# A change to a kernel

A Trainium2 kernel in raw Bass. Each change is traced through the code before it is run; then its result is given, and at the end why.

## The inputs

From the reference program:

~~~python
D_MODEL = 1024
BATCH = 1
SEQ = 128
DEPTH = 1
DEC_BATCH = 1
DEC_SEQ = 512
PAST_LEN = 128
GRID_W = 64
BRANCH_WIDTH = 512
N_BRANCH = 3
A_DK = 128
A_DV = 128
A_HEADS = BRANCH_WIDTH // A_DV
A_CHUNK = 16
B_WIDTH = BRANCH_WIDTH
HY_BANDS = 16
HY_EMB = 1 + 2 * HY_BANDS
HY_FFN = 64
C_HEAD_DIM = 64
C_HEADS = BRANCH_WIDTH // C_HEAD_DIM
C_WIDTH = BRANCH_WIDTH
C_DECAY_LORA = 64
C_AAA_LORA = 64
C_GATE_LORA = 128
A_COLS = 3 * A_HEADS * A_DK + A_HEADS * A_DV + BRANCH_WIDTH
B_COLS = 3 * B_WIDTH
C_COLS = 3 * C_WIDTH + 2 * C_DECAY_LORA + 2 * C_AAA_LORA + C_GATE_LORA
IN_COLS = A_COLS + B_COLS + C_COLS + N_BRANCH * D_MODEL
P_HEADS = 8
P_NKEYS = 128
P_EXPERTS = P_NKEYS * P_NKEYS
P_TOPK = 16
P_KEY_DIM = 128
P_BLOCK = 128
EPS = 1e-6
RWKV_GN_EPS = 64e-5
kernel_name = 'hybrid_flow_prefix_trunk_step'
~~~

The reference program's inputs, by name, type and shape:

~~~text
x_prompt: float32 [1, 128, 1024]
x_sample: float32 [1, 512, 1024]
state_hgrn: float32 [1, 1, 2, 4, 128, 128]
state_rwkv: float32 [1, 1, 2, 8, 64, 64]
c: float32 [1, 1024]
c_ctx: float32 [1024]
w_ada: float32 [1, 1024, 6144]
b_ada: float32 [1, 6144]
norm1: float32 [1, 1024]
norm2: float32 [1, 1024]
w_in: float32 [1, 1024, 9088]
hgrn_lb_logits: float32 [2, 1, 512]
hgrn_norm: float32 [1, 128]
hy_conv_w: float32 [1, 3, 1536]
hy_conv_b: float32 [1, 1536]
hy_w1: float32 [1, 33, 64]
hy_b1: float32 [1, 64]
hy_freq1: float32 [1, 64]
hy_w2: float32 [1, 64, 64]
hy_b2: float32 [1, 64]
hy_freq2: float32 [1, 64]
hy_w3: float32 [1, 64, 1024]
hy_delta: float32 [1, 512]
hy_bias: float32 [1, 512]
rw_mu: float32 [1, 1920]
rw_w0: float32 [1, 2, 512]
rw_w2: float32 [1, 2, 64, 512]
rw_a0: float32 [1, 2, 512]
rw_a2: float32 [1, 2, 64, 512]
rw_g2: float32 [1, 128, 512]
rw_kk: float32 [1, 512]
rw_ka: float32 [1, 512]
rw_rk: float32 [1, 8, 64]
rw_ln_g: float32 [1, 512]
rw_ln_b: float32 [1, 512]
w_branch: float32 [1, 3, 512, 1024]
w_out: float32 [1, 1024, 1024]
p_wq: float32 [1, 1024, 1024]
p_key1: float32 [1, 128, 64]
p_key2: float32 [1, 128, 64]
p_u: float32 [1, 16384, 1024]
p_v: float32 [1, 16384, 1024]
final_norm: float32 [1024]
~~~

## The kernel

This version passes the check below. Parts that the changes do not touch are left out, as marked.

~~~python
import math
from contextlib import ExitStack
import numpy as np
import concourse.bass as bass
from concourse import mybir
F32 = mybir.dt.float32
I32 = mybir.dt.int32
U32 = mybir.dt.uint32
ALU = mybir.AluOpType
ACT = mybir.ActivationFunctionType
AX = mybir.AxisListType.X
P = 128
D = 1024
KD = D // P
LP, LS = 128, 512
T = LP + LS
# ... lines 17 to 24 left out
HD = 64
# ... lines 26 to 30 left out
HEADS_P, NKEYS, TOPK = 8, 128, 16
# ... lines 32 to 57 left out
    return K.nc.scalar.activation(out, x, ACT.Ln, scale=scale, bias=K.eps[:, col:col + 1])
def rsqrt_exp(K, out):
    return K.nc.scalar.activation(out, out, ACT.Exp, scale=-0.5)
# ... lines 61 to 77 left out
class Modulation:
    CW, PER = 512, 4
    def __init__(self, nc, ctx, K, A, name, chunks, bufs, ps=None):
        self.nc, self.K, self.A, self.chunks, self.bufs = nc, K, A, chunks, bufs
# ... lines 82 to 109 left out
    def take(self, act, i):
        act.wait_ge(self.used, i + 1)
        self.nc.scalar.activation(self.rows[:, i], self.ps_r[:], ACT.Copy).then_inc(self.row_taken, 1)
# ... lines 113 to 120 left out
        K, n = self.K, self.PER * 2
# ... lines 122 to 128 left out
        K = self.K
# ... lines 130 to 134 left out
class ModulationByHalves:
    def __init__(self, nc, ctx, K, A, name, chunks):
        self.nc, self.K, self.A, self.chunks = nc, K, A, chunks
# ... lines 138 to 166 left out
    def take(self, act, i):
# ... lines 168 to 170 left out
        self.nc.scalar.activation(self.rows[:], self.ps_r, ACT.Copy).then_inc(self.row_taken, 1)
# ... lines 172 to 175 left out
        K, m = self.K, 4 * self.chunks[i]
# ... lines 177 to 182 left out
        K = self.K
# ... lines 184 to 189 left out
class Projection:
    RING, BANKS = 4, 2
    def __init__(self, nc, ctx, K, A, name, tiles, array="w_in", ring=None, ps=None):
        self.array = array
        self.nc, self.K, self.A, self.tiles = nc, K, A, tiles
# ... lines 195 to 203 left out
    def load(self, sp, i):
        if i >= self.RING:
            sp.wait_ge(self.proj_done, i - self.RING + 1)
        sp.dma_start(self.w[:, i % self.RING], self.A[self.array][self.tiles[i]]).then_inc(
# ... lines 208 to 228 left out
def hgrn_stage(nc, K, A):
    with ExitStack() as ctx:
        def sb(name, shape):
            return ctx.enter_context(nc.sbuf_tensor("hg_" + name, shape, F32))
# ... lines 233 to 238 left out
        with ExitStack() as pctx:
# ... lines 240 to 252 left out
            with nc.Block() as block:
# ... lines 254 to 292 left out
                def _(act):
# ... lines 294 to 316 left out
                    for i in range(NT):
                        act.wait_ge(pr.proj_done, i + 1)
                        if i < 4:
                            dst, fn = qT[:, i], ACT.Silu
                        elif i < 12:
                            dst, fn = fT[:, i - 4], ACT.Sigmoid
                        else:
                            dst, fn = gT[:, i - 12], ACT.Silu
                        nc.scalar.activation(halves(dst), pr.out(i), fn).then_inc(pr.proj_taken, 1)
# ... lines 326 to 368 left out
        S = sb("S", [P, 3, DK])
# ... lines 370 to 388 left out
        with nc.Block() as block:
# ... lines 390 to 412 left out
            def _(act):
                def take_hyena(n):
                    i, c = n // 2, n % 2
                    act.wait_ge(hy_mm, n + 1)
                    nc.scalar.activation(hyena_raw(K, i)[:, c * HALF:(c + 1) * HALF], ps_y[:, 0:HALF],
                                         ACT.Copy).then_inc(hy_taken, 1)
                for g in range(8):
# ... lines 420 to 433 left out
                    nc.scalar.activation(khat[:, g % 2], ps_t[:, 0:T].rearrange("p (c t) -> p c t", t=P),
                                         ACT.Copy).then_inc(khat_ready, 1)
# ... lines 436 to 527 left out
            def _(dve):
# ... lines 529 to 532 left out
                def prepare(g):
# ... lines 534 to 545 left out
                    def sums():
# ... lines 547 to 649 left out
def hyena_stage(nc, K, A):
    with ExitStack() as ctx:
        def sb(name, shape):
            return ctx.enter_context(nc.sbuf_tensor("hy_" + name, shape, F32))
# ... lines 654 to 665 left out
        with ExitStack() as c1:
            def tb(name, shape):
                return c1.enter_context(nc.sbuf_tensor("hy_" + name, shape, F32))
# ... lines 669 to 692 left out
            with nc.Block() as block:
# ... lines 694 to 705 left out
                def _(pe):
# ... lines 707 to 747 left out
                    for q, chunks in enumerate(SEQ_OF):
# ... lines 749 to 756 left out
                        last.then_inc(sums, 1)
                @block.scalar
                def _(act):
                    y = K.yT[0]
                    def pad(n):
# ... lines 762 to 773 left out
                        nc.scalar.activation(R[:, b, 2 + HALF:2 + T], o[:, 1], ACT.Copy).then_inc(
# ... lines 775 to 789 left out
                    def take_z(c):
                        act.wait_ge(zt_done, c + 1)
                        nc.scalar.activation(z_tok[:, c], ps_t[:, c % 2], ACT.Copy).then_inc(zt_taken, 1)
# ... lines 793 to 833 left out
                def _(dve):
# ... lines 835 to 859 left out
                    def head(h):
# ... lines 861 to 904 left out
                    dve.wait_ge(sums, 2)
# ... lines 906 to 919 left out
        with ExitStack() as c1:
# ... lines 921 to 925 left out
            with nc.Block() as block:
# ... lines 927 to 972 left out
                def _(act):
                    act.wait_ge(k_mm, 1)
                    nc.scalar.activation(G[:, 0], ps_k[:, 0], ACT.Copy).then_inc(k_copied, 1)
                    act.wait_ge(z_mm, 1)
                    nc.scalar.activation(Z[:, 0], ps_z[:, 0], ACT.Copy).then_inc(z_copied, 1)
                    for f in range(2):
# ... lines 979 to 981 left out
                        nc.scalar.activation(odd_k[:], ps_k[:, 1], ACT.Copy).then_inc(k_copied, 1)
# ... lines 983 to 985 left out
                        nc.scalar.activation(odd_z[:], ps_z[:, 1], ACT.Copy).then_inc(z_copied, 1)
# ... lines 987 to 1040 left out
MERGE_ORDER = [(m, b) for m in range(KD) for b in range(3)]
GATES = [G_TILE0 + KD * b + m for m, b in MERGE_ORDER]
class Uses:
# ... lines 1044 to 1047 left out
        self.owner, self.value, self.index = [], [], {}
        self.count = {"v": 0, "s": 0}
    def add(self, key, owner):
        self.index[key] = len(self.owner)
# ... lines 1052 to 1063 left out
    def wait_mm(self, eng, key):
        eng.wait_ge(self.mm_done, self.index[key] + 1)
    def read(self, ins, key):
        ins.then_inc(self.sems[self.owner[self.index[key]]], 1)
def rwkv_stage(nc, K, A, x3, h_tok, keys):
    with ExitStack() as ctx:
        def sb(name, shape):
            return ctx.enter_context(nc.sbuf_tensor("rw_" + name, shape, F32))
# ... lines 1072 to 1091 left out
        gate = gates_ctx.enter_context(nc.sbuf_tensor("rw_gate", [P, T], F32))
# ... lines 1093 to 1101 left out
        def gate_store(sp, i):
            sp.wait_ge(gate_taken, i + 1)
            sp.dma_start(A["gate_scratch"][i], gate[:]).then_inc(gate_out, 16)
        def take_gate(act, i):
# ... lines 1106 to 1108 left out
            nc.scalar.activation(halves(gate[:]), gate_ps[:, :, 0:HALF], ACT.Copy).then_inc(gate_taken, 1)
# ... lines 1110 to 1122 left out
        with ExitStack() as c1:
# ... lines 1124 to 1128 left out
            with nc.Block() as block:
                @block.sync
                def _(sp):
                    for i in range(C_TILES):
                        pr.load(sp, i)
                        if i == 3:
                            for b in range(2):
                                sp.dma_start(A["y_scratch"][b], K.yT[b][:]).then_inc(y_out, 16)
# ... lines 1137 to 1147 left out
                def _(act):
                    act.wait_ge(zeroed, 1)
                    for i in range(C_TILES):
# ... lines 1151 to 1158 left out
                        nc.scalar.activation(gp[:, b, 1 + r0:9, 1:1 + GRID_W],
                                             o[:, 1].rearrange("p (r c) -> p r c", c=GRID_W),
                                             ACT.Copy).then_inc(pr.proj_taken, 1)
# ... lines 1162 to 1165 left out
                def _(dve):
# ... lines 1167 to 1169 left out
                    for i in range(C_TILES):
                        dve.wait_ge(pr.proj_taken, i + 1)
                        b = i % 2
                        dst = (rT, kT, vT)[i // 4][:, i % 4] if i < 12 else lo[:, i - 12]
# ... lines 1174 to 1188 left out
        with ExitStack() as c1:
# ... lines 1190 to 1194 left out
            with nc.Block() as block:
# ... lines 1196 to 1218 left out
                def _(act):
# ... lines 1220 to 1228 left out
                    for c in range(NCH):
                        act.wait_ge(v_done, c + 1)
                        nc.scalar.activation(v_tok[:, c], ps_t[:, c % 2], ACT.Copy).then_inc(v_taken, 1)
# ... lines 1232 to 1242 left out
        with ExitStack() as c1:
            def wb(name, shape):
                return c1.enter_context(nc.sbuf_tensor("rw_" + name, shape, F32))
# ... lines 1246 to 1256 left out
            own = [K.yT[b][:].rearrange("p k t -> p (k t)").rearrange("p (n h c t) -> p n h c t", n=4, h=2, c=NCH)
# ... lines 1258 to 1311 left out
            with nc.Block() as block:
# ... lines 1313 to 1512 left out
                def _(act):
# ... lines 1514 to 1544 left out
                    for w in range(8):
                        take((w, "bt"), b_tok[:])
                        take((w, "kt"), kd_tok[:])
                        for name, owner, hh in STEPS:
                            if owner != "s":
                                continue
                            dst = {"U2": U2, "D4": D4, "T": D_}.get(name)
                            if dst is None:
                                dst = U2 if name[0] == "Y" else D2
# ... lines 1554 to 1582 left out
                def _(dve):
# ... lines 1584 to 1590 left out
                    def sums(w):
# ... lines 1592 to 1702 left out
        with ExitStack() as c1:
            def mb(name, shape):
                return c1.enter_context(nc.sbuf_tensor("mg_" + name, shape, F32))
            RINGW, UNITS = 6, 5
# ... lines 1707 to 1709 left out
            sig, part, rstd = mb("gate", [P, 3 * KD, P]), mb("part", [P, 4, P]), mb("rstd", [P, P])
# ... lines 1711 to 1714 left out
            w_in = [sem(f"mw_in{i}") for i in range(RINGW)]
            y_in = [sem(f"y_in{b}") for b in range(2)]
            gn = {x: sem("gn_" + x) for x in ("mean", "cent", "sq", "var", "log", "root", "rk", "bon", "bond", "gmm", "norm")}
            (g2_in, sig_in, x_in, rest_in, gated, br_mm, br_taken, summed, out_mm, out_taken, sq_done, sum_done,
             log_done, root_done, scaled, shifted, tok_mm, q_mm) = (sem("mg_" + x) for x in (
                 "g2_in", "sig_in", "x_in", "rest_in", "gated", "br_mm", "br_taken", "summed", "out_mm",
                 "out_taken", "sq_done", "sum_done", "log_done", "root_done", "scaled", "shifted", "tok_mm", "q_mm"))
            wpair = lambda n: w[:, n % RINGW].rearrange("p (a k) n -> p a k n", a=2)
# ... lines 1723 to 1731 left out
            with nc.Block() as block:
                @block.sync
                def _(sp):
                    def weights(n):
                        if n >= RINGW:
                            f = n - RINGW
                            if f < PAIRS:
                                sp.wait_ge(br_mm, f // 2 + 1)
                            elif f < PAIRS + KD:
                                sp.wait_ge(out_mm, f - PAIRS + 1)
                            else:
                                sp.wait_ge(q_mm, f - PAIRS - KD + 1)
                        if n < PAIRS:
                            i = 3 * (2 * (n % 4)) + n // 4
                            ins = sp.dma_start(wpair(n), A["w_branch"][i:i + 4:3].rearrange("a p k n -> p a k n"))
                        elif n < PAIRS + KD:
                            ins = sp.dma_start(w[:, n % RINGW], A["w_out"][n - PAIRS])
                        else:
                            ins = sp.dma_start(w[:, n % RINGW], A["p_wq"][n - PAIRS - KD])
                        ins.then_inc(w_in[n % RINGW], 16)
                    sp.dma_start(K.yT[0][:, :, 0:LP], A["y_scratch"][0][:, :, 0:LP]).then_inc(y_in[0], 16)
# ... lines 1753 to 1755 left out
                    sp.dma_start(sig[:], A["gate_scratch"][:, :, 0:P].rearrange("g p t -> p g t")).then_inc(sig_in, 16)
                    weights(2)
                    sp.dma_start(K.yT[1][:, :, 0:LP], A["y_scratch"][1][:, :, 0:LP]).then_inc(y_in[1], 16)
                    for n in range(3, PAIRS + 2 * KD):
# ... lines 1760 to 1763 left out
                        elif m in (0, 2):
                            sp.dma_start(K.yT[m // 2][:, :, LP:T], A["y_scratch"][m // 2][:, :, LP:T]).then_inc(rest_in, 16)
                        elif m == 4:
                            sp.dma_start(keys[:], A["p_keys"]).then_inc(rest_in, 16)
                        elif 5 <= m < 9:
                            sp.dma_start(K.early_gate[:, m - 5], A["gate_scratch"][m - 5][:, LP:T]).then_inc(rest_in, 16)
# ... lines 1770 to 1775 left out
                def _(pe):
                    def weights(n):
                        pe.wait_ge(w_in[n % RINGW], 16 * (n // RINGW + 1))
# ... lines 1779 to 1803 left out
                    def branch(q):
# ... lines 1805 to 1817 left out
                        last.then_inc(br_mm, 1)
                    def out(half):
                        pe.wait_ge(summed, 6)
                        for m in range(4 * half, 4 * half + 4):
# ... lines 1822 to 1826 left out
                            last.then_inc(out_mm, 1)
# ... lines 1828 to 1832 left out
                    def tokens():
                        pe.wait_ge(shifted, KD)
                        for k in range(KD):
                            last = nc.tensor.transpose(ps[:, TOK + k // 4, (k % 4) * P:(k % 4 + 1) * P], h[:, k], K.ident)
                        last.then_inc(tok_mm, 1)
                    def query(hd):
                        weights(PAIRS + KD + hd)
                        for k in range(KD):
                            last = nc.tensor.matmul(ps[:, OUT + hd // 4, (hd % 4) * P:(hd % 4 + 1) * P],
                                                    w[:, (PAIRS + KD + hd) % RINGW, k], h[:, k],
                                                    start=(k == 0), stop=(k == KD - 1))
                        last.then_inc(q_mm, 1)
# ... lines 1845 to 1848 left out
                    branch(0)
                    branch(1)
                    mean(1)
                    branch(2)
                    bonus(1)
                    var(1)
                    branch(3)
                    gmm(1)
                    branch(4)
                    mean(2)
                    branch(5)
# ... lines 1860 to 1870 left out
                    tokens()
# ... lines 1872 to 1882 left out
                def _(act):
# ... lines 1884 to 1919 left out
                    for k in range(KD):
                        act.wait_ge(scaled, k + 1)
                        nc.scalar.activation(h[:, k], h[:, k], ACT.Identity,
                                             bias=K.mod[:, 3 * KD + k, 0:1]).then_inc(shifted, 1)
                    square(4)
                    act.wait_ge(tok_mm, 1)
                    nc.scalar.activation(h_tok[:].rearrange("p (a n) -> p a n", a=2), ps[:, TOK:TOK + 2], ACT.Copy)
                    log(4)
                    exp(4)
                    for b in range(2):
                        act.wait_ge(q_mm, 4 * b + 4)
                        nc.scalar.activation(K.yT[b][:, :, 0:P], ps[:, OUT + b].rearrange("p (h t) -> p h t", t=P), ACT.Copy)
                @block.vector
                def _(dve):
                    link = lambda ins: K.dve.link(dve, ins)
                    def keys_of(u):
                        for j in (range(4) if u == 0 else [u - 1]):
                            t = slice(0, LP) if u == 0 else slice(LP, T)
# ... lines 1938 to 1947 left out
                    def finish(u):
                        dve.wait_ge(gn["root"], u + 1)
                        link(nc.vector.tensor_tensor(of(y, u), of(y, u), root_of(u), ALU.mult))
                        for j in (range(4) if u == 0 else [u - 1]):
                            t = slice(0, LP) if u == 0 else slice(LP, T)
# ... lines 1953 to 1959 left out
                    def branch(q):
                        b, m = q // 2, slice(4 * (q % 2), 4 * (q % 2) + 4)
                        dve.wait_ge(br_mm, q + 1)
                        dve.wait_ge(gated, b + 1)
                        if b == 0:
                            nc.vector.tensor_tensor(merged[:, m], bank(BRANCH + q % 2, 0), sig_of[:, m, b],
                                                    ALU.mult).then_inc(br_taken, 1)
                            dve.sem_inc(summed, 1)
                        else:
                            dve.wait_ge(summed, q)
                            nc.vector.tensor_tensor(part[:], bank(BRANCH + q % 2, 0), sig_of[:, m, b],
                                                    ALU.mult).then_inc(br_taken, 1)
                            dve.wait_ge(br_taken, q + 1)
                            nc.vector.tensor_tensor(merged[:, m], merged[:, m], part[:], ALU.add).then_inc(summed, 1)
                    def outputs(half):
                        dve.wait_ge(out_mm, 4 * half + 4)
# ... lines 1976 to 1987 left out
                    branch(0)
                    branch(1)
                    centre(1)
                    branch(2)
                    add_bonus(1)
                    branch(3)
                    finish(1)
                    branch(4)
                    centre(2)
                    branch(5)
# ... lines 1998 to 2002 left out
                    outputs(1)
                    dve.wait_ge(root_done, 1)
                    for k in range(KD):
                        nc.vector.scalar_tensor_tensor(out=h[:, k], in0=x3[:, k, 0:P], scalar=K.gain[:, 1, k, 0:1],
                                                       in1=rstd[:], op0=ALU.mult, op1=ALU.mult).then_inc(scaled, 1)
                    finish(3)
                    centre(4)
# ... lines 2010 to 2017 stand in the diff
PER = RING // BATCH
def peer_stage(nc, K, A, x3, h_tok0, keys):
    with ExitStack() as ctx:
        def sb(name, shape, dt=F32):
            return ctx.enter_context(nc.sbuf_tensor("pr_" + name, shape, dt))
        def sem(name):
            return K.sem("pr_" + name)
# ... lines 2025 to 2034 left out
        pick = sb("pick", [P, 2, HEADS_P, TOPK])
        zsum = sb("zsum", [P, HEADS_P])
        gate = sb("gate", [P, 3, HEADS_P, TOPK])
        experts = sb("experts", [P, 3, SLOTS], I32)
        now = sb("now", [P, 2, RING], I32)
        rows = sb("rows", [P, RING, 2, D])
        dot8, act8, weight = (sb(x, [P, RING]) for x in ("dot8", "act8", "weight"))
# ... lines 2042 to 2048 stand in the diff
        y_tok = sb("y_tok", [P, D])
        h_tok1 = part[:].rearrange("p a t -> p (a t)")
        rstd = sb("rstd", [P, GW])
        q_s = K.Y[:].rearrange("p b k t -> p (b k) t")[:, 0:KD]
        sq = q_s
        h_tok = [h_tok0[:], h_tok1]
        ps_s = ctx.enter_context(nc.psum_tensor("pr_pss", [P, 2, HEADS_P, NKEYS], F32))
        ps_y = ctx.enter_context(nc.psum_tensor("pr_psy", [P, 2, 2, 512], F32))
        tiles = ps_s[:].rearrange("p a h n -> p (a h n)").rearrange("p (b n) -> p b n", n=LS)
        rows_in = [sem(f"rows_in{i}") for i in range(RING)]
        w_in = [sem(f"w_in{i}") for i in range(RINGW)]
        g_in = [sem(f"g_in{i}") for i in range(GRING)]
# ... lines 2061 to 2067 left out
        (gated, br_mm, br_taken, summed, out_mm, out_taken, sq_done, sum_done, log_done, root_done, scaled, shifted,
         q_mm, q_taken, tok_mm, tok_taken) = (sem("m_" + x) for x in (
             "gated", "br_mm", "br_taken", "summed", "out_mm", "out_taken", "sq_done", "sum_done", "log_done",
             "root_done", "scaled", "shifted", "q_mm", "q_taken", "tok_mm", "tok_taken"))
        iota = K.con[:, CCOL["iota"]:CCOL["iota"] + TOPK]
        wpair = lambda n: w[:, n % RINGW].rearrange("p (a k) n -> p a k n", a=2)
# ... lines 2074 to 2079 left out
        LAST = [slice(0, 2), slice(2, 4), slice(4, 6), slice(6, 7), slice(7, 8)]
        EARLY = 8
        BRANCHES = 3 * KD
        HALVES = 2 * TURNS
        TASKS = {}
        def plan(what, first, at):
            c, h = at[0]
            for x, n in enumerate(at[1]):
# ... lines 2088 to 2106 stand in the diff
            n = USERS.index(task)
            if task[0] == "scores":
                last = {}
                for what, i in USERS[max(n - 4, 0):n]:
                    last[what] = max(i, last.get(what, 0))
                return list(last.items())
            back = since(n)
            return [USERS[n - 4] if back >= 4 else USERS[n - back - 1]]
# ... lines 2115 to 2121 stand in the diff
            return slice(GW * g, GW * g + GW)
        with nc.Block() as block:
# ... lines 2124 to 2155 stand in the diff
                    sp.dma_start(A["out_y"][:, :, o], x3[:, :, o]).then_inc(fin_out, 16)
                o = slice((NCH - 1) * P, T)
                for a in range(2):
                    sp.wait_ge(fin_scaled, NCH + a)
                    ks = slice(4 * a, 4 * a + 4)
                    sp.dma_start(A["out_y"][:, ks, o], x3[:, ks, o]).then_inc(fin_out, 16)
                sp.wait_ge(fin_out, 16 * (NCH + 1))
# ... lines 2163 to 2194 left out
            def _(pe):
                def weights(n):
                    if n >= RINGW:
                        pe.wait_ge(w_in[n % RINGW], 16 * (n // RINGW))
                def free(task):
                    for what, i in before(task):
                        if what == "scores":
                            pe.wait_ge(s_taken, i + 1)
                        elif what == "branch":
                            pe.wait_ge(br_taken, i + 1)
                        elif what == "out":
                            pe.wait_ge(out_taken, i + 1)
                        elif what == "sums":
                            pe.wait_ge(log_done, i + 1)
                        else:
                            pe.wait_ge(q_taken, i + 1)
                def transposes(c, src, done):
                    for k in range(KD):
                        last = nc.tensor.transpose(ps_y[:, c % 2, k // 4, (k % 4) * P:(k % 4 + 1) * P], src(k), K.ident)
# ... lines 2214 to 2232 stand in the diff
                            last = nc.tensor.matmul(tile(what, i), w[:, n % RINGW, k], hs_[:, k, own(g)],
                                                    start=(k == 0), stop=(k == KD - 1))
                        last.then_inc(out_mm, 1)
                    elif what == "sums":
                        free((what, i))
                        pe.wait_ge(sq_done, KD * (i + 1))
                        for k in range(KD):
                            last = nc.tensor.matmul(tile(what, i), K.ones, sq[:, k, tokens(i)], start=(k == 0),
# ... lines 2241 to 2248 stand in the diff
                        for k in range(KD):
                            last = nc.tensor.matmul(tile(what, i), w[:, n % RINGW, k], hs_[:, k, own(g)],
# ... lines 2251 to 2257 stand in the diff
                    else:
                        scores(i)
                def scores(c):
# ... lines 2261 to 2267 stand in the diff
                            last = nc.tensor.matmul(ps_s[:, a, h], q_s[hp, h, c * P:(c + 1) * P], keys[hp, :],
                                                    start=True, stop=True)
                            last.then_inc(s_mm, 1)
                def tasks(c, h):
                    for what, x in TASKS.get((c, h), []):
                        task(what, x)
                def turn(c, i, first, y_of=None, planned=True):
                    g = i + c * TURNS
                    for r in range(RING):
# ... lines 2277 to 2281 left out
                        if c == 0 and r in BY_VECTOR:
                            pe.wait_ge(acc_done, 1 + len(BY_VECTOR) * i + BY_VECTOR.index(r) + 1)
# ... lines 2284 to 2300 left out
                def combine(c):
# ... lines 2302 to 2312 left out
                    else:
                        if c == 3:
                            scores(4)
                        for i in range(1, 4):
                            turn(c, i, False)
                            if c == 3 and i == 2:
                                task("tok", 4)
# ... lines 2320 to 2346 left out
                for i in range(EARLY):
                    task("branch", i)
# ... lines 2349 to 2352 left out
            def _(act):
                def take(c):
# ... lines 2355 to 2357 left out
                    nc.scalar.activation(s[:], ps_s[:].rearrange("p a h n -> p (a h) n"), ACT.Copy).then_inc(s_taken, 1)
                def softmax(part):
                    c, h0, h1 = PARTS[part]
                    act.wait_ge(arg_done, part + 1)
                    nc.scalar.activation(gate[:, c % 3, h0:h1], gate[:, c % 3, h0:h1], ACT.Exp).then_inc(exp_done, 1)
                def weigh(c, i, o):
                    flat_gate = gate[:, c % 3].rearrange("p h k -> p (h k)")
                    for r in range(o.start, o.stop):
                        nc.scalar.activation(weight[:, r:r + 1], flat_gate[:, bass.ds(i * RING + r, 1)], ACT.Copy,
                                             scale=act8[:, r:r + 1]).then_inc(w_done, 1)
                def turn(c, i, first=False, between=None, planned=True):
                    g = i + c * TURNS
                    for b in range(PER):
# ... lines 2371 to 2379 left out
                        for r in range(o.start, o.stop):
# ... lines 2381 to 2383 left out
                            nc.scalar.activation(diag[:, r], K.ident, ACT.Copy,
# ... lines 2385 to 2390 left out
                def last_turn(c):
                    g = TURNS - 1 + c * TURNS
                    for b, o in enumerate(LAST):
# ... lines 2394 to 2397 left out
                        for r in range(o.start, o.stop):
                            act.wait_ge(w_done, g * RING + r + 1)
                            act.wait_ge(v_used, (g - 1) * RING + r + 1)
                            nc.scalar.activation(diag[:, r], K.ident, ACT.Copy,
                                                 scale=weight[:, r:r + 1]).then_inc(diag_done, 1)
                def take_y(c):
# ... lines 2404 to 2406 left out
                    nc.scalar.activation(y_tok[:].rearrange("p (a n) -> p a n", a=2), ps_y[:, c % 2],
                                         ACT.Copy).then_inc(y_taken, 1)
                def take_tok(c):
                    act.wait_ge(tok_mm, c)
                    nc.scalar.activation(h_tok[c % 2].rearrange("p (a n) -> p a n", a=2), ps_y[:, c % 2],
                                         ACT.Copy).then_inc(tok_taken, 1)
                def open_gate(i):
                    if i >= GRING:
                        act.wait_ge(g_in[i % GRING], 16 * (i // GRING))
                    nc.scalar.activation(mg[:, i % GRING], mg[:, i % GRING], ACT.Tanh, scale=0.5).then_inc(gated, 1)
                def follow(c, h):
                    for what, x in TASKS.get((c, h), []):
                        if what == "branch":
                            open_gate(x)
                    for what, x in TASKS.get(back(c, h, 1), []):
                        if what == "out":
                            g, k = divmod(x, KD)
                            act.wait_ge(out_taken, x + 1)
                            nc.scalar.activation(sq[:, k, tokens(g)], x3[:, k, tokens(g)], ACT.Square).then_inc(
                                sq_done, 1)
                        elif what == "q":
                            g, h = divmod(x, KD)
                            act.wait_ge(q_mm, x + 1)
                            nc.scalar.activation(q_s[:, h, tokens(g)], tile("q", x), ACT.Copy).then_inc(q_taken, 1)
                        elif what == "sums":
                            act.wait_ge(sum_done, x + 1)
                            rsqrt_log(K, rstd[:], tile("sums", x), 1.0 / D, "rms").then_inc(log_done, 1)
                            act.wait_ge(log_done, x + 1)
                            rsqrt_exp(K, rstd[:]).then_inc(root_done, 1)
                    for what, x in TASKS.get(back(c, h, 2), []):
                        if what == "sums":
                            for k in range(KD):
                                act.wait_ge(scaled, KD * x + k + 1)
                                nc.scalar.activation(hs_[:, k, own(x)], hs_[:, k, own(x)], ACT.Identity,
                                                     bias=K.mod[:, 3 * KD + k, 1:2]).then_inc(shifted, 1)
                take(0)
                for i in range(EARLY):
# ... lines 2444 to 2465 left out
                def last_y(c):
                    act.wait_ge(y_done, c + 1)
                    act.wait_ge(t_done, c)
                    for a in range(2):
                        o = slice(a * 512, a * 512 + 512)
                        nc.scalar.activation(y_tok[:, o], ps_y[:, c % 2, a], ACT.Copy).then_inc(half_taken, 1)
# ... lines 2472 to 2511 left out
            def _(dve):
# ... lines 2513 to 2534 left out
                def rows_of(c, hs):
                    if c >= 3:
                        dve.wait_ge(w_done, (c - 2) * SLOTS)
                    nc.vector.tensor_tensor(gate[:, c % 3, hs], best[:, hs], bc(best[:, hs, 0:1], shape(hs)[:3]),
# ... lines 2539 to 2564 left out
                def route(part):
                    c, h0, h1 = PARTS[part]
# ... lines 2567 to 2575 left out
                def gates(part):
                    c, h0, h1 = PARTS[part]
                    dve.wait_ge(exp_done, part + 1)
                    g, z = gate[:, c % 3, h0:h1], zsum[:, h0:h1]
# ... lines 2580 to 2582 left out
                def turn(c, i, part=None, after_batch=None):
                    g = i + c * TURNS
                    for b in range(PER):
# ... lines 2586 to 2593 left out
                        if part is not None and b == 0:
                            gates(part)
                        dve.sem_inc(dots_done, 1)
                        if c == 0:
                            for r in BY_VECTOR:
                                if o.start <= r < o.stop:
                                    dve.wait_ge(w_done, g * RING + r + 1)
                                    dve.wait_ge(acc_done, 1 + len(BY_VECTOR) * i + BY_VECTOR.index(r))
# ... lines 2602 to 2635 left out
                def final_scale(c):
                    dve.wait_ge(fin_root, c + 1)
                    for k in range(KD):
                        xs = x3[:, k, c * P:(c + 1) * P]
                        ins = nc.vector.scalar_tensor_tensor(
                            out=xs, in0=xs, scalar=K.par[:, PCOL["final"] + k:PCOL["final"] + k + 1], in1=rstd_f,
                            op0=ALU.mult, op1=ALU.mult)
                        if c == NCH - 1 and k == 3:
# ... lines 2644 to 2660 stand in the diff
                    for what, x in TASKS.get(back(c, h, 1), []):
                        if what == "branch":
                            branch(x)
                        elif what == "out":
                            g, k = divmod(x, KD)
                            dve.wait_ge(out_mm, x + 1)
                            nc.vector.scalar_tensor_tensor(out=x3[:, k, tokens(g)], in0=tile("out", x),
                                                           scalar=K.half[:, k:k + 1], in1=x3[:, k, tokens(g)],
                                                           op0=ALU.mult, op1=ALU.add).then_inc(out_taken, 1)
                    for what, x in TASKS.get(back(c, h, 2), []):
                        if what == "sums":
                            dve.wait_ge(root_done, x + 1)
                            for k in range(KD):
                                nc.vector.scalar_tensor_tensor(out=hs_[:, k, own(x)], in0=x3[:, k, tokens(x)],
# ... lines 2675 to 2687 left out
                soon, routes[1] = routes[1][:EARLY // 2], routes[1][EARLY // 2:]
                for i in range(EARLY):
                    branch(i)
# ... lines 2691 to 2723 left out
def build(nc, A):
    with ExitStack() as ctx:
        K = Kern()
        def sb(name, shape, dt=F32):
            return ctx.enter_context(nc.sbuf_tensor(name, shape, dt))
        K.par = sb("par", [P, NPAR])
        K.con = sb("con", [P, NCONST])
        K.mod = sb("mod", [P, 48, 2])
        K.gain = sb("gain", [P, 2, KD, 2])
        K.lb = sb("lb", [P, 3, 8])
        K.eps = sb("eps", [P, len(EPSILONS)])
        K.silu = sb("silu", [P, KD * 2])
        K.half = sb("half", [P, KD])
        K.hT = sb("hT", [P, KD, T])
        K.nc, K.taken = nc, []
        K.dve = Order(nc.alloc_semaphore("dve_order"))
        K.ident = K.con[:, CCOL["ident"]:CCOL["ident"] + P]
        K.ones = K.con[:, CCOL["ones"]:CCOL["ones"] + P]
        K.blk64 = K.con[:, CCOL["blk64"]:CCOL["blk64"] + P]
        with ExitStack() as c2:
            K.Y = c2.enter_context(nc.sbuf_tensor("yT", [P, 3, 4, T], F32))
            K.yT = [K.Y[:, b] for b in range(3)]
            with nc.sbuf_tensor("raw", [P, HY_AHEAD - 8, T], F32) as K.raw, \
                    nc.sbuf_tensor("gT", [P, 4, T], F32) as K.gT:
# ... lines 2748 to 2754 left out
            K.early_gate = K.early[:, 4 * KD * P:].rearrange("p (r t) -> p r t", r=GRING)
# ... lines 2756 to 2764 left out
def host_consts():
# ... lines 2766 to 2769 left out
    tl = np.linspace(0.0, 1.0, LS, dtype=np.float32)
    con[:, CCOL["tneg"]] = -np.linspace(0.0, 1.0, LP, dtype=np.float32)
# ... lines 2772 to 2776 left out
    own = lambda x: np.concatenate([x[H64[0], H64[0]], x[H64[1], H64[1]]])
    for v, w in enumerate(LEVELS[1:]):
        same = (s // (2 * w)) == (t // (2 * w))
        hg[:, 0, v * HD:(v + 1) * HD] = own(same & (s % (2 * w) < w) & (t % (2 * w) >= w))
        hg[:, 1, v * HD:(v + 1) * HD] = own(same & (t % (2 * w) < w) & (s % (2 * w) >= w))
    hg[:, :, (NL - 1) * HD:NL * HD] = own(np.eye(P))[:, None]
# ... lines 2783 to 2787 left out
def rwkv_masks():
    r, c = np.meshgrid(np.arange(P), np.arange(P), indexing="ij")
    m = np.zeros((P, 2, SYS_W), np.float32)
    own = lambda x: np.concatenate([x[0:HD, 0:HD], x[HD:P, HD:P]])
    near = (r // 16) == (c // 16)
    for d, before in enumerate((r < c, r > c)):
# ... lines 2794 to 2796 left out
        m[:, d, LB] = own(before.T)
        m[:, d, LBT] = own(before & near)
    b = np.zeros((P, 3, HD), np.float32)
    b[:, 0] = own(near)
    for i, w in enumerate((16, 32)):
        b[:, 1 + i] = own(((r // (2 * w)) == (c // (2 * w))) & ((r // w) != (c // w)))
# ... lines 2803 to 2817 left out
def layout(inputs):
# ... lines 2819 to 2829 left out
    tiles = w_in.reshape(KD, P, -1, P).transpose(2, 1, 0, 3)
# ... lines 2831 to 2867 left out
    A = {k: nc.dram_tensor("in_" + k, v.shape, mybir.dt.from_np(v.dtype), kind="ExternalInput").ap()
         for k, v in arrays.items()}
    for k, s in OUTS.items():
        A[k] = nc.dram_tensor(k, s, F32, kind="ExternalOutput").ap()
    for k, s in SCRATCH.items():
        A[k] = nc.dram_tensor(k, s, F32, kind="Internal").ap()
# ... lines 2874 to 2879 left out
~~~

## The check

Each version is built for the chip and then run in the instruction-level simulator with its race detector on. The run must end, and the outputs must be finite and agree with the reference within bounds. A version can fail by a data race, a semaphore race, a deadlock, NaN or inf, wrong values, a read of memory that it has not written, or a refusal by the build. The simulator fills memory that was never written with NaN and refuses most reads of bytes that still belong to an earlier tile.

## Change 1, to the kernel above

~~~diff
--- before.py
+++ after.py
@@ -2010,8 +2010,7 @@
                     add_bonus(4)
                     finish(4)
 PAIRS = 3 * KD // 2
-GROUPS, GW, GRING = 1, 4 * P, 4
-LOADS = PAIRS + 2 * KD
+GW, GRING = 2 * P, 4
 RING = 8
 TURNS = SLOTS // RING
 BATCH = 2
@@ -2042,7 +2041,7 @@
         diag = sb("diag", [P, RING, P])
         RINGW = 4
         w, mg = K.early_w, K.early_gate
-        part = sb("part", [P, 2, GW])
+        part = sb("part", [P, 2, LS])
         acc = sb("acc", [P, D])
         sq_f, rstd_f = acc[:].rearrange("p (k t) -> p k t", k=KD), sb("rstd_f", [P, P])[:]
         hs_ = sb("hs", [P, KD, LS])
@@ -2088,19 +2087,26 @@
                 for _ in range(n):
                     TASKS.setdefault((c + (h + x) // HALVES, (h + x) % HALVES), []).append((what, first))
                     first += 1
-        plan("branch", EARLY, ((0, 0), [2, 2, 3, 2, 2, 3, 2]))
-        plan("out", 0, ((0, 8), [1, 1, 2] * 2))
-        plan("sums", 0, ((0, 15), [1]))
-        plan("q", 0, ((0, 18), [1, 1, 2] * 2))
+        plan("branch", EARLY, ((0, 0), [2, 1, 2, 2, 1, 2, 2, 1, 2, 1]))
+        plan("out", 0, ((0, 11), [2, 1, 2, 1, 2]))
+        plan("sums", 0, ((0, 17), [1]))
+        plan("q", 0, ((0, 20), [2, 1, 2, 1, 2]))
         plan("tok", 1, ((0, 24), [1]))
         plan("scores", 1, ((0, 25), [1]))
+        plan("out", KD, ((0, 27), [1] * KD))
         plan("tok", 2, ((1, 4), [1]))
+        plan("sums", 1, ((1, 4), [1]))
+        plan("q", KD, ((1, 7), [1] * 5))
         plan("scores", 2, ((1, 12), [1]))
+        plan("q", KD + 5, ((1, 14), [1] * 3))
         plan("tok", 3, ((2, 5), [1]))
         plan("scores", 3, ((2, 6), [1]))
         BY_VECTOR = (2, 6)
         USERS = [("scores", 0)] + [("branch", i) for i in range(EARLY)] + [
             task for at in sorted(TASKS) for task in TASKS[at] if task[0] != "tok"] + [("scores", 4)]
+        USES = [task for task in USERS if task[0] in ("branch", "out", "q")]
+        LOADED = [task for task in USES if task[0] != "branch" or task[1] % 2 == 0]
+        load_of = lambda what, i: LOADED.index((what, i - i % 2 if what == "branch" else i))
         since = lambda n: n - max(m for m in range(n) if USERS[m][0] == "scores") - 1
         BANK = {task: since(n) % 4 for n, task in enumerate(USERS) if task[0] != "scores"}
         def before(task):
@@ -2115,7 +2121,7 @@
         def back(c, h, n):
             return (c, h - n) if h >= n else (c - 1, h - n + HALVES)
         def tile(what, i):
-            return tiles[:, BANK[what, i], 0:GW]
+            return tiles[:, BANK[what, i], 0:LS if what == "branch" else GW]
         def tokens(g):
             return slice(LP + GW * g, LP + GW * g + GW)
         def own(g):
@@ -2124,32 +2130,29 @@
             @block.sync
             def _(sp):
                 def weights(n):
-                    g, m = divmod(n - RINGW, LOADS)
-                    if m < PAIRS:
-                        sp.wait_ge(br_mm, BRANCHES * g + 2 * m + 2)
-                    elif m < PAIRS + KD:
-                        sp.wait_ge(out_mm, KD * g + m - PAIRS + 1)
+                    what, i = LOADED[n - RINGW]
+                    if what == "branch":
+                        sp.wait_ge(br_mm, i + 2)
+                    elif what == "out":
+                        sp.wait_ge(out_mm, i + 1)
                     else:
-                        sp.wait_ge(q_mm, KD * g + m - PAIRS - KD + 1)
-                    m = n % LOADS
-                    if m < PAIRS:
-                        ins = sp.dma_start(wpair(n), A["w_branch"][2 * m:2 * m + 2].rearrange("a p k n -> p a k n"))
-                    elif m < PAIRS + KD:
-                        ins = sp.dma_start(w[:, n % RINGW], A["w_out"][m - PAIRS])
+                        sp.wait_ge(q_mm, i + 1)
+                    what, i = LOADED[n]
+                    if what == "branch":
+                        ins = sp.dma_start(wpair(n), A["w_branch"][i:i + 2].rearrange("a p k n -> p a k n"))
+                    elif what == "out":
+                        ins = sp.dma_start(w[:, n % RINGW], A["w_out"][i % KD])
                     else:
-                        ins = sp.dma_start(w[:, n % RINGW], A["p_wq"][m - PAIRS - KD])
+                        ins = sp.dma_start(w[:, n % RINGW], A["p_wq"][i % KD])
                     ins.then_inc(w_in[n % RINGW], 16)
                 def gate(i):
-                    g, m = divmod(i, BRANCHES)
                     sp.wait_ge(br_taken, i - GRING + 1)
-                    sp.dma_start(mg[:, i % GRING], A["gate_scratch"][m][:, tokens(g)]).then_inc(g_in[i % GRING], 16)
-                for g in range(GROUPS):
-                    for m in range(LOADS):
-                        if LOADS * g + m >= RINGW:
-                            weights(LOADS * g + m)
-                        if 2 <= m - GRING // 2 and 2 * m - GRING < BRANCHES:
-                            gate(2 * m - GRING)
-                            gate(2 * m - GRING + 1)
+                    sp.dma_start(mg[:, i % GRING], A["gate_scratch"][i][:, LP:T]).then_inc(g_in[i % GRING], 16)
+                for n in range(RINGW, len(LOADED)):
+                    weights(n)
+                    if 2 * n - GRING < BRANCHES:
+                        gate(2 * n - GRING)
+                        gate(2 * n - GRING + 1)
                 for c in range(NCH - 1):
                     sp.wait_ge(fin_scaled, c + 1)
                     o = slice(c * P, (c + 1) * P)
@@ -2214,19 +2217,17 @@
                     last.then_inc(done, 1)
                 def task(what, i):
                     if what == "branch":
-                        g, j = divmod(i, BRANCHES)
-                        m, b = MERGE_ORDER[j]
-                        n = LOADS * g + j // 2
+                        m, b = MERGE_ORDER[i]
+                        n = load_of(what, i)
                         weights(n)
                         free((what, i))
                         for k in range(KW):
-                            last = nc.tensor.matmul(tile(what, i), wpair(n)[:, j % 2, k], K.yT[b][:, k, tokens(g)],
+                            last = nc.tensor.matmul(tile(what, i), wpair(n)[:, i % 2, k], K.yT[b][:, k, LP:T],
                                                     start=(k == 0), stop=(k == KW - 1))
                         last.then_inc(br_mm, 1)
                     elif what == "out":
-                        g, x = divmod(i, KD)
-                        n = LOADS * g + PAIRS + x
-                        pe.wait_ge(summed, BRANCHES * (g + 1))
+                        g, n = i // KD, load_of(what, i)
+                        pe.wait_ge(summed, BRANCHES)
                         weights(n)
                         free((what, i))
                         for k in range(KD):
@@ -2241,8 +2242,7 @@
                                                     stop=(k == KD - 1))
                         last.then_inc(sum_done, 1)
                     elif what == "q":
-                        g, x = divmod(i, KD)
-                        n = LOADS * g + PAIRS + KD + x
+                        g, n = i // KD, load_of(what, i)
                         pe.wait_ge(shifted, KD * (g + 1))
                         weights(n)
                         free((what, i))
@@ -2251,7 +2251,7 @@
                                                     start=(k == 0), stop=(k == KD - 1))
                         last.then_inc(q_mm, 1)
                     elif what == "tok":
-                        pe.wait_ge(shifted, KD)
+                        pe.wait_ge(shifted, KD * ((i - 1) // 2 + 1))
                         if i >= 2:
                             pe.wait_ge(added, i - 1)
                         transposes(i, lambda k: hs_[:, k, (i - 1) * P:i * P], tok_mm)
@@ -2261,7 +2261,7 @@
                     free(("scores", c))
                     if c:
                         pe.wait_ge(s_taken, c)
-                        pe.wait_ge(q_taken, KD)
+                        pe.wait_ge(q_taken, KD * ((c - 1) // 2 + 1))
                     for h in range(HEADS_P):
                         for a in range(2):
                             hp = slice(64 * a, 64 * a + 64)
@@ -2644,17 +2644,16 @@
                             ins.then_inc(fin_scaled, 1)
                     ins.then_inc(fin_scaled, 1)
                 def branch(i):
-                    g, j = divmod(i, BRANCHES)
-                    m, b = MERGE_ORDER[j]
+                    m, b = MERGE_ORDER[i]
                     dve.wait_ge(br_mm, i + 1)
                     dve.wait_ge(gated, i + 1)
-                    dst = hs_[:, m, own(g)] if b == 0 else part[:, b - 1]
+                    dst = hs_[:, m] if b == 0 else part[:, b - 1]
                     nc.vector.scalar_tensor_tensor(out=dst, in0=mg[:, i % GRING], scalar=1.0, in1=tile("branch", i),
                                                    op0=ALU.add, op1=ALU.mult).then_inc(br_taken, 1)
                     if b:
                         dve.wait_ge(br_taken, i + 1)
                         dve.wait_ge(summed, i)
-                        nc.vector.tensor_tensor(hs_[:, m, own(g)], hs_[:, m, own(g)], dst, ALU.add).then_inc(summed, 1)
+                        nc.vector.tensor_tensor(hs_[:, m], hs_[:, m], dst, ALU.add).then_inc(summed, 1)
                     else:
                         dve.sem_inc(summed, 1)
                 def follow(c, h):
~~~

### Trace

1. The diff, hunk by hunk.
- Constants: `GW` goes from 512 to 256; `GROUPS` and `LOADS` go.
- `part` becomes `[P, 2, LS]`, still 512 wide per row.
- Plan: branches at (0,0) to (0,9), out 0..7, sums 0, q 0..7, then out 8..15, sums 1 and q 8..15. New lists `USES` and `LOADED`, new `load_of`.
- `tile`: 512 columns for a branch, 256 otherwise.
- Sync queue: `weights` and `gate` follow `LOADED`; ring `w`, semaphores `w_in`, `br_mm`, `out_mm`, `q_mm`.
- TensorE `task`: load index from `load_of`; waits on `summed`, `shifted`. "tok" and `scores` wait on `shifted`/`q_taken` by group.
- VectorE `branch`: `hs_[:, m]` whole.

2. Plan counts. `HEADS_P * TOPK` is 128 picks; with `RING = 8`, assuming `SLOTS` is that product, `TURNS` is 16 and `HALVES` 32. Branch: 2+1+2+2+1+2+2+1+2+1 = 16, so 8..23. Out 0..7 takes halves 11..15 (2+1+2+1+2 = 8). Sums 0 is at 17. Q 0..7 takes halves 20..24. Out 8..15 takes (0,27)..(0,31), (1,0)..(1,2). Sums 1 is at (1,4), beside "tok" 2. Q 8..12 takes (1,7)..(1,11). Q 13, 14, 15 take (1,14), (1,15), (1,16). All 16 outs and 16 qs are planned once. The counts close.

3. Weight ring. `LOADED` holds 12 branch pairs, 8 outs, 8 qs, 8 outs, 8 qs: 44. Loads 0..3 are branches 0, 2, 4, 6, the early ones. n=4: the sync queue waits `br_mm >= 2`, and loads branch pair 8; TensorE waits `w_in[0] >= 16`. Middle, n=20 (q 0): it waits on `LOADED[16]`, out 4, `out_mm >= 5`. Last, n=43 (q 15): it waits on `LOADED[39]`, q 11, `q_mm >= 12`; TensorE waits `w_in[3] >= 160`, and loads 7, 11, ..., 43 are ten. Gates run from n=4 (4, 5) to n=13 (22, 23). Closed.

4. PSUM banks. Does a task overwrite an unread tile? Out 8 is first after scores 1, so `back` is 0 and it waits `s_taken >= 2`. Out 12 waits on out 8's `out_taken`. Sums 1 waits on out 12, q 8 on out 13. Scores 2 waits on the last four users, q 9..12, which occupy the four banks. Q 13, 14, 15 wait `s_taken >= 3`, and scores 3 waits `q_taken >= 16`. Each bank is guarded. The place of `take(1)` and `take(2)` on ScalarE is left out, so whether out 8 at (0,27) can block is not decided here.

5. Shared `rstd`, 256 wide, over two groups. ScalarE writes it for sums 1 after `sum_done >= 2`; VectorE's last reads for group 0 raised `scaled` to 8, which ScalarE itself waited for in the shift of group 0. Ordered.

6. `sq` and `q_s` share `K.Y`. Group 1 squares go to columns 384..639, while scores 1 and 2 read 128..383. Group 1's q copies follow its sums matmuls through `root_done`, `scaled`, `shifted` and `q_mm`. Disjoint or ordered.

7. `hs_`. VectorE scales `own(0)`, columns 0..255, after out 0..7; outs 8..15 read 256..511 and are complete (`out_mm` 16 waited by VectorE) before `own(1)` is scaled. "tok" 1 and 2 read group 0, "tok" 3 and 4 group 1, with `shifted` 8 and 16. These waits hold if each group is shifted exactly once.

8. Is each group shifted exactly once? ScalarE `follow(c, h)` ends with `for what, x in TASKS.get(back(c, h, 2), [])`. Before it, in the "q" arm, stands `g, h = divmod(x, KD)`. That rebinds the parameter `h`, so the closing lookup uses the q tile number, not the half.

9. The old plan by hand: q 0..7 sit in halves 18..23, so follows 19..24 leave `h` between 0 and 7, looking at (-1,30) up to (0,5). The only sums was at (0,15), and the true lookups (0,17)..(0,22) held none. The rebinding had no effect there.

10. The new plan. Follows (0,21)..(0,25) leave `h` = 1, 2, 4, 5, 7: lookups (-1,31), (0,0), (0,2), (0,3), (0,5), all without sums. Follows (1,8)..(1,12) take q 8..12, `h` = 0..4: lookups (0,30), (0,31), (1,0), (1,1), (1,2), outs only. Follow (1,15) takes q 13, `h` = 5: (1,3), empty. Follow (1,16) takes q 14, `h` = 6: `back(1, 6, 2)` = (1,4), which holds sums 1. Follow (1,17) takes q 15, `h` = 7: (1,5), empty.

11. So at follow (1,16) the "sums" arm runs again with x=1. The proper run was at follow (1,6). `act.wait_ge(scaled, KD * x + k + 1)` asks for 9..16, already met. Then eight activations rewrite `hs_[:, k, own(1)]` in place with `bias=K.mod[:, 3 * KD + k, 1:2]`, and raise `shifted` from 16 to 24. Group 1 gets the bias twice.

12. Who reads those bytes then? Q 15 at (1,16) on TensorE reads `hs_[:, k, own(1)]` for k = 0..7. Its waits are `shifted >= 16` (met since follow (1,6)), `w_in`, and `s_taken >= 3`. None requires the second shift. On the other side ScalarE has waited `q_mm >= 15`, which covers q 14 and not q 15. The Trainium skill's architecture page says engines run in parallel and synchronise only through semaphores. The rewrite and q 15's read belong to the same half with no edge between them in the printed lines. The surrounding turn lines are partly left out; an ordering there through `diag_done` could only order the pair one way, and the double bias would remain.

13. Later effect: "tok" 3 and "tok" 4 transpose group 1's `hs_` with the bias doubled, so `h_tok` for chunks 3 and 4 is wrong even without the race. The extra `shifted` increments meet no later wait above 16, so they stop nothing.

14. Remaining: `part` at 1024 elements still rearranges into `h_tok1`. Branch operands are `tile` 512, `hs_[:, m]` 512 and `part` 512; the size of `K.early` is on a left-out line. No new space is needed.

15. Weighing. The second shift of group 1 is certain from the printed loop. It first appears as a ScalarE write to `hs_` columns 256..511 unordered with TensorE's q 15 read, which a race detector should report before outputs are compared. Doubled bias in chunks 3 and 4 ranks second, as wrong values. A block at out 8 on the unseen `take(1)` is only possible. The forecast is a data race.

Verdict before the run: it fails with a data race (chance of passing: 4 in 100).

### Result

The version failed with a data race.

~~~text
RaceCondition: Single-core race (core 0)
READ(pr_hs) without proper synchronization with prior op WRITE(pr_hs) which is Activation instruction #1104, but this READ is only synchronized with Activation instructions through #1102.
Prior Instruction I-17351 : ACT Activation wait:S[pr_m_scaled]>=9 out=[dt.float32@pr_hs_set+256:[[4096, 128], [1, 256]]] in=[dt.float32@pr_hs_set+256:[[4096, 128], [1, 256]], dt.float32@mod_set+49:[[96, 128], [1, 1]], 1, 0] func=ActivationFunctionType.Identity  update:S[pr_m_shifted]++1
Current Instruction I-14944 :  PE Matmult wait:S[pr_s_taken]>=3 out=[dt.float32@pr_pss_set+1024:[[2048, 128], [1, 256]]] in=[dt.float32@pr_hs_set+256:[[4096, 128], [1, 256]], dt.float32@early_set+3072:[[6144, 128], [1, 128]]] start_tensor_calc=True stop_tensor_calc=False tile_size=(128, 128) tile_position=(0, 0) 
~~~

## Trying a fix

Steps 8 to 12 found it. The prior write, `scaled>=9` with bias at `mod_set+49`, is the repeated shift of x=1 at k=0; the Matmult (`s_taken>=3`, bank 2 at 1024, ring slot 3 at 3072) is q 15. Giving the q tile its own name keeps the half `h`.

~~~diff
--- before.py
+++ after.py
@@ -2426,7 +2426,7 @@
                                 sq_done, 1)
                         elif what == "q":
-                            g, h = divmod(x, KD)
+                            g, k = divmod(x, KD)
                             act.wait_ge(q_mm, x + 1)
-                            nc.scalar.activation(q_s[:, h, tokens(g)], tile("q", x), ACT.Copy).then_inc(q_taken, 1)
+                            nc.scalar.activation(q_s[:, k, tokens(g)], tile("q", x), ACT.Copy).then_inc(q_taken, 1)
                         elif what == "sums":
                             act.wait_ge(sum_done, x + 1)
~~~

With `h` kept, follow (1,16) looks up (1,14), which holds only q 13. Sums 0 is shifted at follow (0,19) and sums 1 at follow (1,6), once each, so `shifted` ends at 16 and q 15 reads settled bytes. `k` is rebound by the later shift loop and is not read across arms. No space or semaphore count is added. A fault in the later turns, such as the order around tok 3 and scores 3, may still have been hidden; a pass is likely. Chance of passing: 87 in 100.

The patched version passed the check.

The pass confirms the cure: group 1 is shifted once and q 15 no longer meets a second write. It does not test every schedule, and the patched version was not run on a chip. The patch only renames a variable in two lines, adds no wait, and gives up neither an overlap nor any part of the change. The printed VectorE `follow` already uses `g, k`, so it needs no such repair.

## Why change 1 failed

The deciding rule is that two engines' accesses to the same bytes, one of them a write, need a semaphore between them; the Trainium skill's architecture page gives it. Before the change only the place of the single "sums" protected these lines, because no mistaken lookup reached it. A chip would be harmed too, since the bias is added to group 1 twice on any schedule (not run).

The trace in hindsight. The forecast of a data race was right, and steps 8 and 10 to 12 decided it. Step 2 assumed `SLOTS` is 128 from `HEADS_P * TOPK`. Step 4 left open where `take(1)` stands, and step 12 left open the turn lines. The race shows that the turn lines do not order this pair; the pass of the patched version shows that out 8 does not block, and it settles step 14's doubt about `K.early` as well. The double bias of steps 11 and 13 is the same fault's second effect. Its wrong values were not observed separately, because the race was reported first.

To carry over. When a change plans new tasks into a schedule that a Python function looks up by its parameters, check whether any loop body rebinds a parameter before a later lookup, and work out that lookup for every new task.
